# Building the interleaved expert table in device DRAM from the Pool queue during the prompt mixer phase, in place of a host-concatenated input

A Trainium2 kernel in raw Bass, reviewed for correctness before it was run.

## The reference

~~~python
import jax
import jax.numpy as jnp
from jax import lax
import numpy as np
D_MODEL = 1024
BATCH = 1
SEQ = 1024
DEPTH = 1
DEC_BATCH = 8
DEC_SEQ = 16
PAST_LEN = 256
CHUNK = 64
EPS = 1e-6
NEG_INF = -1e30
N_HEADS_A = 8
N_KV_A = 2
GROUP_A = N_HEADS_A // N_KV_A
HEAD_DIM_A = 64
WINDOW = 128
WIN_CHUNKS = WINDOW // CHUNK
BAND = (WIN_CHUNKS + 1) * CHUNK
N_HEADS_B = 4
DK_B = 128
DV_B = 256
Q_A = N_HEADS_A * HEAD_DIM_A
KV_A = N_KV_A * HEAD_DIM_A
Q_B = N_HEADS_B * DK_B
V_B = N_HEADS_B * DV_B
D_IN = Q_A + 2 * KV_A + 2 * Q_B + 2 * V_B + 2 * D_MODEL
SPLITS = (Q_A,
          Q_A + KV_A,
          Q_A + 2 * KV_A,
          Q_A + 2 * KV_A + Q_B,
          Q_A + 2 * KV_A + 2 * Q_B,
          Q_A + 2 * KV_A + 2 * Q_B + V_B,
          Q_A + 2 * KV_A + 2 * Q_B + 2 * V_B)
N_KEYS = 128
N_EXPERTS = N_KEYS * N_KEYS
PEER_HEADS = 8
PEER_QDIM = 256
PEER_HALF = PEER_QDIM // 2
PEER_TOPK = 16
PEER_BLOCK = 128
kernel_name = 'streaming_swa_retention_peer_step'
def rmsnorm(x, g):
    xf = x.astype(jnp.float32)
    y = xf * lax.rsqrt(jnp.mean(xf * xf, axis=-1, keepdims=True) + EPS)
    return y.astype(x.dtype) * g
def alibi_slopes():
    return 2.0 ** (-8.0 * jnp.arange(1, N_HEADS_A + 1, dtype=jnp.float32) / N_HEADS_A)
def retention_log_decay():
    return jnp.log1p(-(2.0 ** (-5.0 - jnp.arange(N_HEADS_B, dtype=jnp.float32))))
def project(h, w_in, b_gate):
    lead = h.shape[:-1]
    z = h @ w_in
    qa, ka, va, qb, kb, vb, rg, bg = jnp.split(z, SPLITS, axis=-1)
    ga, gb = jnp.split(bg + b_gate, 2, axis=-1)
    qa = qa.reshape(*lead, N_KV_A, GROUP_A, HEAD_DIM_A)
    ka = ka.reshape(*lead, N_KV_A, HEAD_DIM_A)
    va = va.reshape(*lead, N_KV_A, HEAD_DIM_A)
    qb = qb.reshape(*lead, N_HEADS_B, DK_B)
    kb = kb.reshape(*lead, N_HEADS_B, DK_B) * (DK_B ** -0.5)
    vb = vb.reshape(*lead, N_HEADS_B, DV_B)
    rg = rg.reshape(*lead, N_HEADS_B, DV_B)
    return qa, ka, va, qb, kb, vb, rg, ga, gb
def swa_attend(q, k, v, q_pos, k_pos, k_valid, sinks):
    s = jnp.einsum('...qkgd,...skd->...kgqs', q, k).astype(jnp.float32) * (HEAD_DIM_A ** -0.5)
    qp = q_pos[..., :, None]
    kp = k_pos[..., None, :]
    dist = jnp.abs(qp - kp).astype(jnp.float32)
    slopes = alibi_slopes().reshape(N_KV_A, GROUP_A, 1, 1)
    s = s - slopes * dist[..., None, None, :, :]
    qc = qp // CHUNK
    kc = kp // CHUNK
    allowed = k_valid[..., None, :] & (kc <= qc) & (kc >= qc - WIN_CHUNKS)
    s = jnp.where(allowed[..., None, None, :, :], s, NEG_INF)
    sink = sinks.astype(jnp.float32).reshape(N_KV_A, GROUP_A, 1, 1)
    m = jnp.maximum(jnp.max(s, axis=-1, keepdims=True), sink)
    p = jnp.exp(s - m)
    denom = jnp.sum(p, axis=-1, keepdims=True) + jnp.exp(sink - m)
    p = (p / denom).astype(v.dtype)
    return jnp.einsum('...kgqs,...skd->...qkgd', p, v)
def swa_prompt(qa, ka, va, sinks):
    b, s_len = ka.shape[:2]
    n_c = s_len // CHUNK
    q = qa.reshape(b, n_c, CHUNK, N_KV_A, GROUP_A, HEAD_DIM_A)
    pad = ((0, 0), (WIN_CHUNKS * CHUNK, 0), (0, 0), (0, 0))
    kp = jnp.pad(ka, pad).reshape(b, n_c + WIN_CHUNKS, CHUNK, N_KV_A, HEAD_DIM_A)
    vp = jnp.pad(va, pad).reshape(b, n_c + WIN_CHUNKS, CHUNK, N_KV_A, HEAD_DIM_A)
    k_band = jnp.concatenate([kp[:, j:j + n_c] for j in range(WIN_CHUNKS + 1)], axis=2)
    v_band = jnp.concatenate([vp[:, j:j + n_c] for j in range(WIN_CHUNKS + 1)], axis=2)
    q_pos = jnp.arange(s_len, dtype=jnp.int32).reshape(n_c, CHUNK)
    k_pos = (jnp.arange(n_c, dtype=jnp.int32)[:, None] - WIN_CHUNKS) * CHUNK + jnp.arange(BAND, dtype=jnp.int32)[None, :]
    o = swa_attend(q, k_band, v_band, q_pos, k_pos, k_pos >= 0, sinks)
    return o.reshape(b, s_len, Q_A), ka[:, s_len - WINDOW:], va[:, s_len - WINDOW:]
def swa_sample(qa, ka, va, cache_k, cache_v, sinks):
    b, n_new = ka.shape[:2]
    k_all = jnp.concatenate([cache_k.astype(ka.dtype), ka], axis=1)
    v_all = jnp.concatenate([cache_v.astype(va.dtype), va], axis=1)
    q_pos = PAST_LEN + jnp.arange(n_new, dtype=jnp.int32)
    k_pos = jnp.concatenate([PAST_LEN - WINDOW + jnp.arange(WINDOW, dtype=jnp.int32), q_pos])
    o = swa_attend(qa, k_all, v_all, q_pos, k_pos, k_pos >= 0, sinks)
    return o.reshape(b, n_new, Q_A), k_all[:, n_new:], v_all[:, n_new:]
def retention_chunk(q, k, v, state):
    n_len = q.shape[1]
    lg = retention_log_decay()
    n = jnp.arange(n_len, dtype=jnp.float32)
    diff = n[:, None] - n[None, :]
    intra = jnp.where(diff >= 0, jnp.exp(jnp.maximum(diff, 0.0) * lg[:, None, None]), 0.0)
    qf = q.astype(jnp.float32)
    kf = k.astype(jnp.float32)
    vf = v.astype(jnp.float32)
    st = state.astype(jnp.float32)
    scores = jnp.einsum('blhd,bmhd->bhlm', qf, kf) * intra
    o = jnp.einsum('bhlm,bmhv->blhv', scores, vf)
    o = o + jnp.einsum('blhd,bhdv->blhv', qf, st) * jnp.exp((n[:, None] + 1.0) * lg)[None, :, :, None]
    k_dec = kf * jnp.exp((n_len - 1.0 - n)[:, None] * lg)[None, :, :, None]
    new_state = jnp.exp(n_len * lg)[None, :, None, None] * st + jnp.einsum('blhd,blhv->bhdv', k_dec, vf)
    return o, new_state
def retention_prompt(qb, kb, vb):
    b, s_len = qb.shape[:2]
    n_c = s_len // CHUNK
    def to_chunks(a):
        return jnp.swapaxes(a.reshape(b, n_c, CHUNK, *a.shape[2:]), 0, 1)
    def step(carry, inp):
        qi, ki, vi = inp
        o, carry = retention_chunk(qi, ki, vi, carry)
        return carry, o
    s0 = jnp.zeros((b, N_HEADS_B, DK_B, DV_B), jnp.float32)
    s_fin, o = lax.scan(step, s0, (to_chunks(qb), to_chunks(kb), to_chunks(vb)))
    return jnp.swapaxes(o, 0, 1).reshape(b, s_len, N_HEADS_B, DV_B), s_fin
def retention_output(o, rg):
    mu = jnp.mean(o, axis=-1, keepdims=True)
    var = jnp.mean(jnp.square(o - mu), axis=-1, keepdims=True)
    on = ((o - mu) * lax.rsqrt(var + EPS)).astype(rg.dtype)
    y = on * jax.nn.silu(rg)
    return y.reshape(*y.shape[:-2], V_B)
def merge_branches(oa, ob, ga, gb, w_branch_a, w_branch_b, w_out):
    mix = jax.nn.sigmoid(ga) * (oa @ w_branch_a) + jax.nn.sigmoid(gb) * (ob @ w_branch_b)
    return mix @ w_out
def peer_ffn(h, w_q, sub_k1, sub_k2, expert_u, expert_v):
    lead = h.shape[:-1]
    ht = h.reshape(-1, D_MODEL)
    n_tok = ht.shape[0]
    n_blk = -(-n_tok // PEER_BLOCK)
    ht = jnp.pad(ht, ((0, n_blk * PEER_BLOCK - n_tok), (0, 0)))
    q = (ht @ w_q).reshape(-1, PEER_HEADS, PEER_QDIM)
    s1 = jnp.einsum('thd,nd->thn', q[..., :PEER_HALF], sub_k1).astype(jnp.float32)
    s2 = jnp.einsum('thd,nd->thn', q[..., PEER_HALF:], sub_k2).astype(jnp.float32)
    v1, i1 = lax.top_k(s1, PEER_TOPK)
    v2, i2 = lax.top_k(s2, PEER_TOPK)
    cand = (v1[..., :, None] + v2[..., None, :]).reshape(-1, PEER_HEADS, PEER_TOPK * PEER_TOPK)
    cidx = (i1[..., :, None] * N_KEYS + i2[..., None, :]).reshape(-1, PEER_HEADS, PEER_TOPK * PEER_TOPK)
    best, pos = lax.top_k(cand, PEER_TOPK)
    idx = jnp.take_along_axis(cidx, pos, axis=-1)
    gate = jax.nn.softmax(best, axis=-1).astype(h.dtype)
    def expert_block(args):
        hb, ib, gb = args
        u = jnp.take(expert_u, ib, axis=0)
        act = jax.nn.gelu(jnp.einsum('td,tkd->tk', hb, u))
        vrows = jnp.take(expert_v, ib, axis=0)
        return jnp.einsum('tk,tkd->td', gb * act, vrows)
    y = lax.map(expert_block, (ht.reshape(n_blk, PEER_BLOCK, D_MODEL),
                               idx.reshape(n_blk, PEER_BLOCK, PEER_HEADS * PEER_TOPK),
                               gate.reshape(n_blk, PEER_BLOCK, PEER_HEADS * PEER_TOPK)))
    return y.reshape(-1, D_MODEL)[:n_tok].reshape(*lead, D_MODEL)
def setup_inputs(seed: int = 0) -> dict:
    key = jax.random.key(seed)
    ks = jax.random.split(key, 20)
    f32 = jnp.float32
    def nrm(k, shape, scale):
        return jax.random.normal(k, shape, f32) * scale
    return {
        'x_prompt': nrm(ks[0], (BATCH, SEQ, D_MODEL), 1.0),
        'x_sample': nrm(ks[1], (DEC_BATCH, DEC_SEQ, D_MODEL), 1.0),
        'cache_swa_k': nrm(ks[2], (DEPTH, DEC_BATCH, WINDOW, N_KV_A, HEAD_DIM_A), 1.0),
        'cache_swa_v': nrm(ks[3], (DEPTH, DEC_BATCH, WINDOW, N_KV_A, HEAD_DIM_A), 1.0),
        'state_ret': nrm(ks[4], (DEPTH, DEC_BATCH, N_HEADS_B, DK_B, DV_B), 0.5),
        'norm_mix': 1.0 + nrm(ks[5], (DEPTH, D_MODEL), 0.01),
        'w_in': nrm(ks[6], (DEPTH, D_MODEL, D_IN), D_MODEL ** -0.5),
        'b_gate': nrm(ks[7], (DEPTH, 2 * D_MODEL), 0.02),
        'attn_sinks': nrm(ks[8], (DEPTH, N_HEADS_A), 0.5),
        'w_branch_a': nrm(ks[9], (DEPTH, Q_A, D_MODEL), Q_A ** -0.5),
        'w_branch_b': nrm(ks[10], (DEPTH, V_B, D_MODEL), V_B ** -0.5),
        'w_out': nrm(ks[11], (DEPTH, D_MODEL, D_MODEL), D_MODEL ** -0.5),
        'norm_ffn': 1.0 + nrm(ks[12], (DEPTH, D_MODEL), 0.01),
        'peer_w_q': nrm(ks[13], (DEPTH, D_MODEL, PEER_HEADS * PEER_QDIM), D_MODEL ** -0.5),
        'peer_sub_k1': nrm(ks[14], (DEPTH, N_KEYS, PEER_HALF), PEER_HALF ** -0.5),
        'peer_sub_k2': nrm(ks[15], (DEPTH, N_KEYS, PEER_HALF), PEER_HALF ** -0.5),
        'peer_u': nrm(ks[16], (DEPTH, N_EXPERTS, D_MODEL), D_MODEL ** -0.5),
        'peer_v': nrm(ks[17], (DEPTH, N_EXPERTS, D_MODEL), PEER_HEADS ** -0.5),
        'norm_final': 1.0 + nrm(ks[18], (D_MODEL,), 0.01),
    }
def reference(x_prompt, x_sample, cache_swa_k, cache_swa_v, state_ret,
              norm_mix, w_in, b_gate, attn_sinks, w_branch_a, w_branch_b, w_out,
              norm_ffn, peer_w_q, peer_sub_k1, peer_sub_k2, peer_u, peer_v, norm_final):
    xp = x_prompt
    xs = x_sample
    kp_rows, vp_rows, sp_fin, ks_rows, vs_rows, ss_fin = [], [], [], [], [], []
    for l in range(DEPTH):
        h = rmsnorm(xp, norm_mix[l])
        qa, ka, va, qb, kb, vb, rg, ga, gb = project(h, w_in[l], b_gate[l])
        oa, k_new, v_new = swa_prompt(qa, ka, va, attn_sinks[l])
        ob, s_new = retention_prompt(qb, kb, vb)
        ob = retention_output(ob, rg)
        xp = xp + merge_branches(oa, ob, ga, gb, w_branch_a[l], w_branch_b[l], w_out[l])
        xp = xp + peer_ffn(rmsnorm(xp, norm_ffn[l]), peer_w_q[l], peer_sub_k1[l], peer_sub_k2[l], peer_u[l], peer_v[l])
        kp_rows.append(k_new)
        vp_rows.append(v_new)
        sp_fin.append(s_new)
        h = rmsnorm(xs, norm_mix[l])
        qa, ka, va, qb, kb, vb, rg, ga, gb = project(h, w_in[l], b_gate[l])
        oa, k_new, v_new = swa_sample(qa, ka, va, cache_swa_k[l], cache_swa_v[l], attn_sinks[l])
        ob, s_new = retention_chunk(qb, kb, vb, state_ret[l])
        ob = retention_output(ob, rg)
        xs = xs + merge_branches(oa, ob, ga, gb, w_branch_a[l], w_branch_b[l], w_out[l])
        xs = xs + peer_ffn(rmsnorm(xs, norm_ffn[l]), peer_w_q[l], peer_sub_k1[l], peer_sub_k2[l], peer_u[l], peer_v[l])
        ks_rows.append(k_new)
        vs_rows.append(v_new)
        ss_fin.append(s_new)
    y_prompt = rmsnorm(xp, norm_final)
    y_sample = rmsnorm(xs, norm_final)
    return (y_prompt, y_sample,
            jnp.stack(kp_rows), jnp.stack(vp_rows), jnp.stack(sp_fin),
            jnp.stack(ks_rows), jnp.stack(vs_rows), jnp.stack(ss_fin))
_drawn_inputs = setup_inputs
def setup_inputs(seed=0):
    import zlib
    import numpy as np
    out = dict(_drawn_inputs(seed))
    spreads = {}
    factors = {'norm_mix': 3.317,
     'b_gate': 5.9,
     'attn_sinks': 33.064,
     'norm_ffn': 12.088,
     'norm_final': 33.398}
    for name, (base, spread) in spreads.items():
        noise = np.random.default_rng([zlib.crc32(name.encode()), seed]).standard_normal(out[name].shape)
        drawn = base * np.exp(spread * noise) if base else spread * noise
        out[name] = jnp.asarray(drawn.astype(out[name].dtype))
    for name, factor in factors.items():
        out[name] = (out[name] * factor).astype(out[name].dtype)
    return out
~~~

## The kernel before

This version passed the check below.

Parts that the change does not touch are left out, as marked.

~~~python
import math
from contextlib import ExitStack
import concourse.bass as bass
import numpy as np
from concourse import mybir
P = 128
D = 1024
KT = D // P
SEQ, DEC_B, DEC_S = 1024, 8, 16
NB = 1 + SEQ // P
CHUNK, WINDOW, EPS, NEG = 64, 128, 1e-6, -1e30
HA, KV, GRP, HD = 8, 2, 4, 64
HB, DK, DV = 4, 128, 256
QA, KA, VA, QB, KB, VB, RG, GA, GB, D_IN = (0, 512, 640, 768, 1280, 1792, 2816, 3840, 4864, 5888)
WT = 16
WC = D_IN // WT
NKEY, PH, TOPK = 128, 8, 16
NEXP = NKEY * NKEY
NK = PH * TOPK
RING = 16
LOW = -3.0e38
LOG_DECAY = [math.log1p(-(2.0 ** (-5.0 - h))) for h in range(HB)]
f32 = mybir.dt.float32
u32 = mybir.dt.uint32
ALU = mybir.AluOpType
ACT = mybir.ActivationFunctionType
AX = mybir.AxisListType
def shape_tables():
    q = np.arange(P)[:, None].astype(np.float64)
    slopes = 2.0 ** -(np.arange(HA) + 1.0)
    k = np.arange(2 * P)[None, :]
    dist = np.abs(P + q - k)
    seen = ((q < CHUNK) & (k < 3 * CHUNK)) | ((q >= CHUNK) & (k >= CHUNK))
    alibi = np.where(seen[:, None, :], -slopes[None, :, None] * dist[:, None, :], NEG)
    row = np.arange(P)
    ks = np.arange(WINDOW + DEC_S)[None, :]
    alibi_s = -slopes[row // DEC_S][:, None] * np.abs(WINDOW + (row % DEC_S)[:, None] - ks)
    lg = np.array(LOG_DECAY)
    m, n = np.arange(P)[:, None], np.arange(P)[None, :]
    intra = np.stack([np.where(n >= m, np.exp((n - m) * g), 0.0) for g in lg], 1) * DK ** -0.5
    same = (m // DEC_S) == (n // DEC_S)
    intra_s = intra * same[:, None, :]
    into = np.exp((np.arange(P) + 1.0)[None, :] * lg[:, None])
    into_s = np.exp((np.arange(P) % DEC_S + 1.0)[None, :] * lg[:, None])
    out = np.exp((P - 1.0 - np.arange(P))[:, None] * lg[None, :]) * DK ** -0.5
    out_s = np.exp((DEC_S - 1.0 - np.arange(P) % DEC_S)[:, None] * lg[None, :]) * DK ** -0.5
    out_s = out_s[:, None, :] * (np.arange(P)[:, None, None] // DEC_S == np.arange(DEC_B)[None, :, None])
    t = {
        "ident": np.eye(P), "alibi": alibi, "alibi_s": alibi_s, "intra": intra, "intra_s": intra_s,
        "into": np.broadcast_to(into[None], (P, HB, P)), "into_s": np.broadcast_to(into_s[None], (P, HB, P)),
        "out_dec": out, "out_dec_s": out_s, "iota16": np.broadcast_to(np.arange(TOPK)[None, :], (P, TOPK)),
    }
    return {n: np.ascontiguousarray(a.reshape(P, -1).astype(np.float32)) for n, a in t.items()}
class Steps:
    def __init__(self, eng, sem, base=0):
        self.eng, self.sem, self.base, self.n = eng, sem, base, 0
    def did(self, ins):
        ins.then_inc(self.sem, 1)
        self.n += 1
    def settle(self):
        self.eng.wait_ge(self.sem, self.base + self.n)
DVE_B = 2
DVE_C = 15
STEPS_C = 1 + (NB - 1) * DVE_B
def trunk_kernel(nc, t, o):
    V, S, G, T = nc.vector, nc.scalar, nc.gpsimd, nc.tensor
    ctx = ExitStack()
    with ctx:
        def sb(stack, name, shape, dt=f32):
            return stack.enter_context(nc.sbuf_tensor(name, shape, dt))
        def sem(name):
            return ctx.enter_context(nc.semaphore(name))
        def dram(name, shape, dt=f32):
            return nc.dram_tensor(name, shape, dt, kind="Internal").ap()
        z_d = dram("z_d", (NB * P, D_IN))
        x1_d = dram("x1_d", (NB * P, D))
        h2_d = dram("h2_d", (NB * P, D))
        idx_d = dram("idx_d", (NB * P, NK), u32)
        gate_d = dram("gate_d", (NB * P, NK))
        ps = ctx.enter_context(nc.psum_tensor("ps", [P, 8, 512], f32))
        ident = sb(ctx, "ident", [P, P])
        s_const = sem("s_const")
        def bank(b, n=1):
            return ps[:, b:b + n, :].rearrange("p b n -> p (b n)")
        def rows(ap, blk):
            return ap[bass.ds(blk * P, P), :] if not isinstance(blk, int) else ap[blk * P:(blk + 1) * P, :]
        s_xt, s_x, s_g, s_kv = sem("s_xt"), sem("s_x"), sem("s_g"), sem("s_kv")
        s_w = [sem(f"s_w{i}") for i in range(2)]
        s_ssq, s_ms, s_sq, s_rstd, s_xg = sem("s_ssq"), sem("s_ms"), sem("s_sq"), sem("s_rstd"), sem("s_xg")
        s_mm, s_zact = sem("s_mm"), sem("s_zact")
        s_zst = [sem(f"s_zst{i}") for i in range(2)]
        s_pool = sem("s_pool")
        AB = 8
        rstd = sb(ctx, "rstd", [P, NB])
        gm = sb(ctx, "gm", [P, KT])
        first = ctx.enter_context(ExitStack())
        Z = sb(first, "Z0", [P, D_IN])
        with ExitStack() as a:
            xg0 = sb(a, "xg0", [P, KT, P])
            xn = sb(a, "xn", [P, NB, D])
            w0 = sb(a, "w0", [P, 2, 2, KT, WC])
            ssq = sb(a, "ssq", [P, NB])
            junk = sb(a, "junk", [P, 2, D])
            with nc.Block() as block:
                @block.sync
                def _(sp):
                    sp.dma_start(gm[:], t["norm_mix"]).then_inc(s_g, 16)
                    sp.dma_start(xg0[:], t["x_t"][:, 0:P].rearrange("(k p) n -> p k n", p=P)).then_inc(s_xt, 16)
                    for p in range(WT // 2):
                        if p == 1:
                            sp.dma_start(xn[:], t["x"].rearrange("(b p) d -> p b d", p=P)).then_inc(s_x, 16)
                            sp.dma_start(ident[:], t["ident"]).then_inc(s_const, 16)
# ... lines 113 to 128 left out
                        S.activation(Z[:, n * WC:(n + 1) * WC], ps[:, n % AB, 0:WC], ACT.Copy, scale=rstd[:, 0:1]).then_inc(s_zact, 1)
                @block.vector
                def _(v):
                    v.wait_ge(s_g, 16)
                    v.wait_ge(s_xt, 16)
                    for k in range(KT):
                        V.tensor_scalar(xg0[:, k, :], xg0[:, k, :], gm[:, k:k + 1], None, ALU.mult).then_inc(s_xg, 1)
                    v.wait_ge(s_ssq, NB)
                    V.tensor_scalar(ssq[:], ssq[:], 1.0 / D, EPS, ALU.mult, ALU.add).then_inc(s_ms, 1)
                    v.wait_ge(s_sq, 1)
                    V.reciprocal(rstd[:], rstd[:]).then_inc(s_rstd, 1)
                @block.tensor
                def _(pe):
                    pe.wait_ge(s_xg, KT)
                    for n in range(WT):
                        p = n // 2
                        if n % 2 == 0:
                            pe.wait_ge(s_w[p % 2], 16 * (p // 2 + 1))
                        if n >= AB:
                            pe.wait_ge(s_zact, n - AB + 1)
                        for k in range(KT):
                            mm = T.matmul(ps[:, n % AB, 0:WC], xg0[:, k, :], w0[:, p % 2, n % 2, k, :],
                                          start=(k == 0), stop=(k == KT - 1))
                        mm.then_inc(s_mm, 1)
        names = ("z1 z1b z2 xld t1 qkv scores sm_s sm_m sm_mx sm_neg sm_d es exp den rden prob pt ptc oat "
                 "oatc st atm ro rok kvp stn stats var rs rstd yn silu ysil yt ytc ga gates ya mixa "
                 "mixb mix mixt mixtc wo x1 ssq2 ms2 sq2 r2 h2 x1st h2st keep kdec").split()
        s = {n: sem("b_" + n) for n in names}
        s_bw, s_bt, s_cache, s_stl, s_sto = sem("b_weights"), sem("b_tables"), sem("b_cache"), sem("b_state_in"), sem("b_state_out")
        s_copy, s_samp, s_wb, s_fin = sem("b_cache_copy"), sem("b_sample_tables"), sem("b_wb_wo"), sem("b_final_rows")
        s_zero, s_qm, s_kdm, s_sread, s_supd, s_smm = sem("b_zero"), sem("b_qm"), sem("b_kdm"), sem("b_sread"), sem("b_supd"), sem("b_smm")
        s_vstep, s_qbd, s_tab = sem("b_dve_step"), sem("b_qbd"), sem("b_prompt_tables")
        def block_buffers(b_, tag):
            return [sb(b_, n + tag, [P] + shape) for n, shape in (
                ("X", [D]),
                ("Pr", [HA, 2 * P]),
                ("PT", [HA, 2, P]),
                ("qbT", [HB, P]), ("kbT", [HB, P]), ("atm", [HB, P]), ("oaT", [GRP, P]), ("yn", [HB, DV]), ("yT", [KT, P]),
                ("bg", [2 * D]), ("gf", [D]), ("wa", [4, D]), ("sink", [HA]), ("mx", [HA]), ("ngm", [HA]), ("es", [HA]),
                ("rs", [HA]), ("stats", [HB, 6]), ("mv", [HB, 2]), ("sdv", [HB]), ("sm2", [4]))]
        with first as b_:
            X, Pr, PT, qbT, kbT, atm, oaT, yn, yT, bg, gf, wa, sink, mx, ngm, es, rs, stats, mv, sdv, sm2 = block_buffers(b_, "_s")
            sink_s = sb(b_, "sink_col", [P, 1])
            with ExitStack() as keys:
                kcT = sb(keys, "kcT", [P, DEC_B, WINDOW + DEC_S])
            HO = sb(b_, "HO_s", [P, D])
            sb(b_, "keys_rest", [P, DEC_B * (WINDOW + DEC_S) - D])
            vc = sb(b_, "vc", [P, DEC_B, P])
            vn = sb(b_, "vn", [DEC_S, DEC_B, P])
            qbd = sb(b_, "qbd", [P, DEC_B, P])
            alibi_s = sb(b_, "alibi_s", [P, WINDOW + DEC_S])
            intra_s = sb(b_, "intra_s", [P, HB, P])
            into_s = sb(b_, "into_s", [P, HB, P])
            out_s = sb(b_, "out_s", [P, DEC_B, HB])
            st_s = sb(b_, "st_s", [P, HB, DEC_B, DV])
            wb = sb(b_, "wb_s", [P, KT, D])
            with ExitStack() as masked:
                qm = sb(masked, "qm", [P, HB, DEC_B, P])
                kdm = sb(masked, "kdm", [P, DEC_B, HB, DK])
            wo = sb(b_, "wo_s", [P, KT, D])
            mixers, gates = [Z[:, 0:RG]], Z[:, RG:]
            def z(lo, n, half=0):
                return mixers[half][:, lo:lo + n] if lo < RG else gates[:, lo - RG:lo - RG + n]
            def load_mixers(sp, blk, half):
                sp.dma_start(mixers[half], rows(z_d[:, 0:RG], blk)).then_inc(s["z1b" if half else "z1"], 16)
            def wait_mixers(eng, blk, half):
                eng.wait_ge(s["z1b" if half else "z1"], 8 * (blk - half) + 16)
            def load_gates(sp, blk):
                sp.dma_start(gates, rows(z_d[:, RG:], blk)).then_inc(s["z2"], 16)
            def load_rows(sp, blk):
                sp.dma_start(X[:], rows(t["x"], blk)).then_inc(s["xld"], 16)
            def store_block(g, blk):
                g.wait_ge(s["x1"], blk + 1)
                g.sem_inc(s_pool, 1)
                g.dma_start(rows(x1_d, blk), X[:]).then_inc(s["x1st"], 16)
                g.wait_ge(s["h2"], blk + 1)
                g.sem_inc(s_pool, 1)
                g.dma_start(rows(h2_d, blk), HO[:]).then_inc(s["h2st"], 16)
            def pe_transposes(pe, blk, half=0):
                wait_mixers(pe, blk, half)
# ... lines 209 to 285 left out
            def dve_retention_norm(v, blk, b0, step):
# ... lines 287 to 290 left out
                step.settle()
                v.sem_inc(s["rok"], 1)
                for h in range(HB):
                    q = V.bn_aggr(mv[:, h, :], stats[:, h, :])
# ... lines 295 to 320 left out
            def dve_norm2(v, blk):
# ... lines 322 to 326 left out
                V.scalar_tensor_tensor(HO[:], X[:], sm2[:, 3:4], gf[:], ALU.mult, ALU.mult).then_inc(s["h2"], 1)
            with nc.Block() as block:
                @block.sync
                def _(sp):
                    sp.sem_inc(s["z1"], 16)
                    sp.sem_inc(s["z2"], 16)
                    sp.dma_start(z_d[0:P, KA:QB], z(KA, QB - KA)).then_inc(s_kv, 16)
                    sp.dma_start(kcT[:, :, 0:WINDOW], t["cache_kt"].rearrange("p (b w) -> p b w", b=DEC_B)).then_inc(s_cache, 16)
# ... lines 335 to 346 left out
                    sp.dma_start(wa[:], t["w_branch_a"].rearrange("(k p) n -> p k n", p=P)).then_inc(s_bw, 16)
                    sp.dma_start(wb[:], t["w_branch_b"].rearrange("(k p) n -> p k n", p=P)).then_inc(s_wb, 16)
                    for src, dst, lo in ((t["cache_k"], o["kc"], KA), (t["cache_v"], o["vc"], VA)):
                        r = dst.rearrange("(b w) c -> b w c", w=WINDOW)
# ... lines 351 to 353 left out
                    sp.wait_ge(s_smm, HB)
                    sp.dma_start(wo[:], t["w_out"].rearrange("(k p) n -> p k n", p=P)).then_inc(s_wb, 16)
                    for h in range(HB):
                        sp.wait_ge(s_supd, h + 1)
# ... lines 358 to 367 left out
                def _(pe):
# ... lines 369 to 400 left out
                    for h in range(HB):
                        if h == 1:
                            pe_gated_transposes(pe, 0)
                            pe.wait_ge(s_bw, 16 * 4)
                            pe.wait_ge(s_wb, 16)
                            pe_branches(pe, 0)
                        if h:
# ... lines 408 to 411 left out
                    pe_mix_transposes(pe, 0)
                    pe.wait_ge(s_wb, 32)
                    pe_output(pe, 0)
                @block.scalar
# ... lines 416 to 430 left out
                def _(v):
# ... lines 432 to 439 left out
                    v.wait_ge(s_samp, 64)
                    diag = bass.AP(tensor=qm[:].tensor, offset=qm[:].offset,
                                   ap=[list(qm[:].ap[0]), [DEC_B * P, HB], [P + DEC_S, DEC_B], [1, DEC_S]])
                    V.tensor_tensor(diag, bank(1).rearrange("p (h b n) -> p h b n", h=HB, b=DEC_B),
# ... lines 444 to 471 left out
                    dve_norm2(v, 0)
        c = {n: sem("c_" + n) for n in "hld ht hcp htc q qc qt qtc sc scc v1 cand b2 ab abf idxf idx gd ge gsum gr gate".split()}
        d = {n: sem("d_" + n) for n in "x1 nf freed gelu act wgt accz y ssq ms sq r yo yst ixl ixd pool gtc".split()}
        s_cw, s_cgate = sem("c_weights"), sem("c_carry")
        s_ring = [sem(f"d_ring{i}") for i in range(RING)]
        UG = NK // PH
        ORDER = [("u", 0)] + [x for g in range(1, PH) for x in (("u", g), ("v", g - 1))] + [("v", PH - 1)]
        USES = 2 * NK // RING
# ... lines 480 to 537 left out
        def pool_gathers(g, blk):
            g.wait_ge(d["ixd"], blk + 1)
            g.sem_inc(d["pool"], 1)
            for n in range(2 * NK):
                kind, grp = ORDER[n // UG]
                if n % 4 == 0:
                    g.wait_ge(d["freed"], 2 * NK * blk + n + 4)
                    g.sem_inc(d["pool"], 1)
                if (kind, n % UG) == ("u", 0) and grp == PH - 1:
                    g.wait_ge(d["ixl"], blk + 1)
                    g.sem_inc(d["pool"], 1)
                k = grp * UG + n % UG
                gather = g.indirect_dma_start(ring[:, n % RING, :], None, t["peer_u"] if kind == "u" else t["peer_v"],
                                              bass.IndirectOffsetOnAxis(ap=IXD[:, k:k + 1], axis=0))
                gather.then_inc(s_ring[n % RING], 16)
        def carry(v):
            v.sem_inc(s_cgate, 1)
        def dve_maxima(vals, src, lo, n, step):
            for i in range(n):
# ... lines 557 to 566 left out
        PARTS = 20
# ... lines 568 to 639 left out
        FIRST_PART = 7
        def dve_experts(v, blk, more):
# ... lines 642 to 645 left out
            for n in range(2 * NK):
# ... lines 647 to 659 left out
                if more and n == 2 * NK - UG // 2:
                    dve_hand_over_places(v, blk + 1)
                row = ring[:, n % RING, :]
                v.wait_ge(s_ring[n % RING], USES * 16 * blk + 16 * (n // RING + 1))
                if kind == "u":
                    V.tensor_tensor_reduce(out=row, in0=row, in1=H2[:], scale=1.0, scalar=0.0, op0=ALU.mult,
                                           op1=ALU.add, accum_out=DOT[:, k:k + 1]).then_inc(d["freed"], 1)
                    if n % UG == UG - 1:
                        v.wait_ge(d["freed"], 2 * NK * blk + RING + n + 1)
                        v.sem_inc(d["act"], 1)
                elif k < 2:
                    V.tensor_scalar(ACC[:, k], row, WG[:, k:k + 1], None, ALU.mult).then_inc(d["freed"], 1)
# ... lines 672 to 687 left out
        with ExitStack() as m:
            kt, io, H, hT, SC, VV, II, IF, CA, BV, BP, AU, AF, I12, IX, GT, GS, IXD, GD, DOT, GE, WG, nf, m4 = search_buffers(m, "_s")
            with ExitStack() as q_:
                wq = sb(q_, "wq_s", [P, KT, PH * 256])
                Q = sb(q_, "Q_s", [P, 16, P])
                qT = sb(q_, "qT_s", [P, 16, P])
            ring = sb(m, "ring_s", [P, RING, D])
            ACC = sb(m, "ACC_s", [P, 2, D])
            X1 = sb(m, "X1_s", [P, D])
            H2 = sb(m, "H2_s", [P, D])
            PB = NB - 1
# ... lines 699 to 702 left out
            GATES_AT, GELU_AT = 16, [24 + 11 * g for g in range(PH)]
            with nc.Block() as block:
                @block.sync
                def _(sp):
                    sp.dma_start(H[:], rows(h2_d, 0)).then_inc(c["hld"], 16)
                    load_search(sp)
                    for k in range(KT):
# ... lines 710 to 713 left out
                    for lo, hi in ((1, 4), (4, WT // 2)):
                        with sp.Fori(lo, hi) as i:
                            for p in range(2):
                                sp.wait_ge(s_mm, WT + PB * (2 * i + p - 1))
                                sp.dma_start(w[:, p].rearrange("p k c -> p (k c)"),
                                             t["w_in"][bass.ds((2 * i + p) * P, P), :]).then_inc(s_w[p], 16)
                        if lo == 1:
                            sp.wait_ge(c["sc"], 1)
                            sp.dma_start(X1[:], rows(x1_d, 0)).then_inc(d["x1"], 16)
                    sp.wait_ge(d["yo"], 1)
                    sp.dma_start(rows(o["y"], 0), X1[:]).then_inc(d["yst"], 16)
                    sp.wait_ge(d["yst"], 16)
                @block.tensor
                def _(pe):
# ... lines 728 to 730 left out
                    pe.wait_ge(s_xg, 2 * KT)
                    with pe.Fori(0, WT // 2) as i:
                        for n in range(2 * PB):
                            p, b = n // PB, n % PB
# ... lines 735 to 742 left out
                def _(act):
                    act.sem_inc(c["v1"], 1)
                    act.sem_inc(s_zact, AB)
                    act_keys_first(act, 0)
                    act_keys_second(act, 0)
# ... lines 748 to 764 left out
                def _(v):
                    v.sem_inc(c["scc"], 1)
                    v.sem_inc(d["gtc"], 1)
                    v.sem_inc(d["freed"], RING)
                    v.wait_ge(s_xt, 16 + 16 * KT)
                    for k in range(KT):
# ... lines 771 to 784 left out
        with ExitStack() as b_:
# ... lines 786 to 788 left out
            HO = sb(b_, "HO", [P, D])
# ... lines 790 to 900 left out
            with nc.Block() as block:
                @block.sync
                def _(sp):
                    load_mixers(sp, 1, 1)
                    sp.dma_start(outd[:], t["out_dec"]).then_inc(s_tab, 16)
                    sp.dma_start(into[:].rearrange("p h n -> p (h n)"), t["into"]).then_inc(s_tab, 16)
                    sp.dma_start(alibi[:].rearrange("p h n -> p (h n)"), t["alibi"]).then_inc(s_tab, 16)
                    sp.dma_start(intra[:].rearrange("p h n -> p (h n)"), t["intra"]).then_inc(s_tab, 16)
                    sp.dma_start(sink[:], t["sinks"].to_broadcast([P, HA])).then_inc(s_tab, 16)
                    sp.dma_start(bg[:], t["b_gate"].to_broadcast([P, 2 * D])).then_inc(s_tab, 16)
                    sp.dma_start(gf[:], t["norm_ffn"].to_broadcast([P, D])).then_inc(s_tab, 16)
                    load_gates(sp, 1)
                    sp.dma_start(wa[:], t["w_branch_a"].rearrange("(k p) n -> p k n", p=P)).then_inc(s_wb, 16)
                    sp.dma_start(wb[:], t["w_branch_b"].rearrange("(k p) n -> p k n", p=P)).then_inc(s_wb, 16)
                    sp.dma_start(wo[:], t["w_out"].rearrange("(k p) n -> p k n", p=P)).then_inc(s_wb, 16)
                    for src, dst in ((KA, o["kp"]), (VA, o["vp"])):
                        sp.dma_start(dst, z_d[(NB - 1) * P:, src:src + P]).then_inc(s_copy, 16)
                    load_mixers(sp, 2, 0)
                    with sp.Fori(1, NB // 2) as pair:
                        for half in range(2):
                            blk = 2 * pair + half
                            sp.wait_ge(s["mixt"], blk)
                            load_gates(sp, blk)
                            sp.wait_ge(s["keep"], blk)
                            sp.wait_ge(s["stn"], blk)
                            load_mixers(sp, blk + 1, 1 - half)
                    sp.wait_ge(s["mixt"], NB - 1)
                    load_gates(sp, NB - 1)
                    sp.wait_ge(s["stn"], NB)
                    sp.dma_start(o["sp"].rearrange("(h p) v -> p h v", p=DK), st[:]).then_inc(s_sto, 16)
                    sp.wait_ge(s_sto, 16 * HB + 16)
                    sp.wait_ge(s_copy, 16 * 6)
                @block.gpsimd
                def _(g):
                    load_rows(g, 1)
                    with g.Fori(2, NB) as blk:
                        store_block(g, blk - 1)
                        g.wait_ge(s["x1st"], 16 * blk)
                        g.sem_inc(s_pool, 1)
                        g.wait_ge(s["h2st"], 16 * blk)
                        g.sem_inc(s_pool, 1)
                        load_rows(g, blk)
                    store_block(g, NB - 1)
                    g.wait_ge(s["x1st"], 16 * NB)
                    g.wait_ge(s["h2st"], 16 * NB)
                @block.tensor
                def _(pe):
                    pe_block(pe, 1, 1, False)
                    pe.wait_ge(s_wb, 16 * 5)
                    with pe.Fori(1, NB // 2) as pair:
                        for half in range(2):
                            pe_block(pe, 2 * pair + half, half, True)
                    pe_block(pe, NB - 1, 0, True)
                    pe_gated_transposes(pe, NB - 1)
                    pe_branches(pe, NB - 1)
                    pe_mix_transposes(pe, NB - 1)
                    pe_output(pe, NB - 1)
                @block.scalar
                def _(act):
                    act_block(act, 1, 1, False)
                    with act.Fori(1, NB // 2) as pair:
                        for half in range(2):
                            act_block(act, 2 * pair + half, half, True)
                    act_block(act, NB - 1, 0, True)
                    act_gate(act, NB - 1)
                    act_gated(act, NB - 1)
                    act_sigmoids(act, NB - 1)
                    act_mix(act, NB - 1)
                    act_norm2(act, NB - 1)
                @block.vector
                def _(v):
                    V.memset(kaT[:, 0], 0.0)
                    V.memset(va[:, 0], 0.0)
                    V.memset(alibi_c[:], NEG).then_inc(s["keep"], 1)
                    V.memset(st[:], 0.0).then_inc(s["stn"], 1)
                    v.wait_ge(s_tab, 16 * 7)
                    dve_block(v, 1, 1, False)
                    with v.Fori(1, NB // 2) as pair:
                        for half in range(2):
                            dve_block(v, 2 * pair + half, half, True)
# ... lines 981 to 985 left out
        RS = 8
        GK = 2
        GR, DR = 8, 4
        e = {n: c[n] for n in "hld ht htc q qc qt qtc sc v1 scc hcp".split()}
        e |= {n: d[n] for n in "gelu gtc ixd ixl y ssq ms sq r yo yst x1 nf".split()}
        e |= {"dot": d["act"], "gdi": d["wgt"], "diag": d["accz"], "free": d["freed"], "h3": sem("e_h3")}
        BEFORE = {"hld": 16, "ht": 1, "htc": 1, "q": 4, "qc": 2, "qt": 1, "qtc": 2, "sc": 1, "v1": 2, "scc": 2, "hcp": 1, "gelu": PH,
                  "gtc": 2, "ixd": 1, "ixl": 1, "y": 1, "ssq": 1, "ms": 1, "sq": 1, "r": 1, "yo": 1, "yst": 16, "x1": 16, "nf": 16,
                  "dot": PH, "gdi": PH, "diag": 1 + GR, "free": RING + 2 * NK, "h3": 0, "ring": 16 * USES, "step": STEPS_C + DVE_C}
        KEYS_H, KEYS_Q, KEYS_T, KEYS_S = 0, 12, 48, 68
        HALVES = 25
        DVE_P = 20
        with ExitStack() as m:
            kt, io, H, hT, SC, VV, II, IF, CA, BV, BP, AU, AF, I12, IX, GT, GS, IXD, GD, DOT, GE, WG, nf, m4 = search_buffers(m, "_p")
            wq = sb(m, "wq", [P, KT, PH * 256])
            Q = sb(m, "Q", [P, 16, P])
            qT = sb(m, "qT", [P, 16, P])
            ring = sb(m, "ring", [P, RS, 2 * D])
            ACC = sb(m, "ACC", [P, D])
            X1 = sb(m, "X1", [P, D])
# ... lines 1006 to 1043 left out
            def pe_values(pe, blk, later):
                for k in range(NK):
# ... lines 1046 to 1048 left out
                    for n in range(2):
                        mm = T.matmul(bank(6 + n), dg[:, k % DR, :], ring[:, k % RS, D + n * 512:D + (n + 1) * 512],
                                      start=(k == 0), stop=(k == NK - 1))
                    mm.then_inc(e["free"], 1)
# ... lines 1053 to 1216 left out
            def dve_values(v, blk, before, more):
# ... lines 1218 to 1220 left out
                for k in range(NK):
                    row = ring[:, k % RS, 0:D]
                    v.wait_ge(s_ring[k % RS], BEFORE["ring"] + 16 * (NK // RS) * (blk - 1) + 16 * (k // RS + 1))
                    V.tensor_tensor_reduce(out=row, in0=row, in1=H2[:], scale=1.0, scalar=0.0, op0=ALU.mult,
                                           op1=ALU.add, accum_out=DOT[:, k:k + 1]).then_inc(e["dot"], 1)
# ... lines 1226 to 1242 left out
            with nc.Block() as block:
                @block.sync
                def _(sp):
                    sp.dma_start(H[:], rows(h2_d, 1)).then_inc(e["hld"], 16)
                    sp.dma_start(H3[:], rows(h2_d, 1)).then_inc(e["h3"], 16)
                    load_search(sp)
                    sp.dma_start(nf[:], t["norm_final"].to_broadcast([P, D])).then_inc(e["nf"], 16)
                    sp.dma_start(X1[:], rows(x1_d, 1)).then_inc(e["x1"], 16)
                    sp.wait_ge(e["ht"], BEFORE["ht"] + 1)
                    sp.dma_start(H[:], rows(h2_d, 2)).then_inc(e["hld"], 16)
                    def load_keys(blk):
                        sp.wait_ge(e["ht"], BEFORE["ht"] + blk - 1)
                        sp.dma_start(H[:], rows(h2_d, blk)).then_inc(e["hld"], 16)
                    def load_next(blk):
                        sp.wait_ge(e["hcp"], BEFORE["hcp"] + blk - 1)
                        sp.dma_start(H3[:], rows(h2_d, blk)).then_inc(e["h3"], 16)
                    def turn_over(blk):
                        sp.wait_ge(e["yo"], BEFORE["yo"] + blk)
                        sp.dma_start(rows(o["y"], blk), X1[:]).then_inc(e["yst"], 16)
                        sp.wait_ge(e["yst"], BEFORE["yst"] + 16 * blk)
                        sp.dma_start(X1[:], rows(x1_d, blk + 1)).then_inc(e["x1"], 16)
                    load_keys(3)
                    load_next(2)
                    with sp.Fori(2, NB - 2) as blk:
                        load_keys(blk + 2)
                        load_next(blk + 1)
# ... lines 1269 to 1272 left out
                    sp.wait_ge(e["yo"], BEFORE["yo"] + NB - 1)
                    sp.dma_start(rows(o["y"], NB - 1), X1[:]).then_inc(e["yst"], 16)
                    sp.wait_ge(e["yst"], BEFORE["yst"] + 16 * (NB - 1))
                @block.tensor
                def _(pe):
# ... lines 1278 to 1280 left out
                    pe_values(pe, 1, 3)
                    with pe.Fori(2, NB - 2) as blk:
                        pe_values(pe, blk, blk + 2)
                    pe_values(pe, NB - 2, None)
                    pe_values(pe, NB - 1, None)
                @block.scalar
                def _(act):
                    act_keys_alone(act, 1)
                    act_gates(act, 1)
                    act_keys_alone(act, 2)
                    act_values(act, 1, None, 2, 3)
                    with act.Fori(2, NB - 2) as blk:
                        act_values(act, blk, blk - 1, blk + 1, blk + 2)
                    act_values(act, NB - 2, NB - 3, NB - 1, None)
                    act_values(act, NB - 1, NB - 2, None, None)
                    act_square(act, NB - 1)
                    act_root(act, NB - 1)
                @block.vector
                def _(v):
                    v.sem_inc(e["diag"], GR)
                    v.wait_ge(s_cw, 32 * (KT + 3))
                    v.wait_ge(e["nf"], BEFORE["nf"] + 16)
                    step = Steps(v, s_vstep, BEFORE["step"])
                    for part in range(HALVES):
                        dve_search(part, v, 1, step)
                    assert step.n == DVE_P, step.n
                    dve_hand_first(v, 1)
                    dve_hand_last(v, 1)
                    dve_values(v, 1, None, 2)
                    with v.Fori(2, NB - 2) as blk:
                        dve_values(v, blk, blk - 1, blk + 1)
                    dve_values(v, NB - 2, NB - 3, NB - 1)
                    dve_values(v, NB - 1, NB - 2, None)
                    dve_sum(v, NB - 1)
                    dve_mean(v, NB - 1)
                    dve_out(v, NB - 1)
                @block.gpsimd
                def _(g):
                    with g.Fori(1, NB) as blk:
                        g.wait_ge(e["ixd"], BEFORE["ixd"] + blk)
                        g.sem_inc(d["pool"], 1)
                        for n in range(NK):
                            if n % GK == 0:
                                g.wait_ge(e["free"], BEFORE["free"] + NK * (blk - 1) + n + GK - RS)
                                g.sem_inc(d["pool"], 1)
                            if n == NK - UG:
                                g.wait_ge(e["ixl"], BEFORE["ixl"] + blk)
                                g.sem_inc(d["pool"], 1)
                            g.indirect_dma_start(ring[:, n % RS, :], None, t["peer_uv"],
                                                 bass.IndirectOffsetOnAxis(ap=IXD[:, n:n + 1], axis=0)).then_inc(s_ring[n % RS], 16)
def kernel(**inputs):
    import concourse.bacc as bacc
    from concourse.bass_utils import run_bass_kernel_spmd
    i = {n: np.asarray(a) for n, a in inputs.items()}
    x = np.concatenate([i["x_sample"].reshape(P, D), i["x_prompt"].reshape(SEQ, D)], 0)
    pair = [h for j in range(GRP) for h in (j, GRP + j)]
    w_in = i["w_in"][0]
    w_in = np.concatenate([w_in[:, :HA * HD].reshape(D, HA, HD)[:, pair].reshape(D, HA * HD), w_in[:, HA * HD:]], 1)
    sinks = i["attn_sinks"][0]
    a = {
        "x": x, "x_t": x.T,
        "w_in": w_in.reshape(KT, P, WT, WC).transpose(2, 1, 0, 3).reshape(WT * P, KT * WC),
        "norm_mix": i["norm_mix"][0].reshape(KT, P).T,
        "b_gate": i["b_gate"], "norm_ffn": i["norm_ffn"], "norm_final": i["norm_final"].reshape(1, D),
        "sinks": sinks.reshape(1, HA), "sinks_rows": np.repeat(sinks, DEC_S).reshape(P, 1),
        "cache_kt": i["cache_swa_k"].reshape(DEC_B * WINDOW, P).T,
        "cache_k": i["cache_swa_k"].reshape(DEC_B * WINDOW, P), "cache_v": i["cache_swa_v"].reshape(DEC_B * WINDOW, P),
        "state": i["state_ret"].reshape(DEC_B * HB * DK, DV),
        "w_branch_a": i["w_branch_a"][0].reshape(HA, HD, D)[pair].reshape(HA * HD, D),
        "w_branch_b": i["w_branch_b"][0], "w_out": i["w_out"][0],
        "peer_w_q": i["peer_w_q"][0], "sub_k1t": i["peer_sub_k1"][0].T, "sub_k2t": i["peer_sub_k2"][0].T,
        "peer_u": i["peer_u"][0], "peer_v": i["peer_v"][0],
        "peer_uv": np.concatenate([i["peer_u"][0], i["peer_v"][0]], 1),
    } | shape_tables()
    outs = {"y": (NB * P, D), "kp": (WINDOW, P), "vp": (WINDOW, P), "sp": (HB * DK, DV),
            "kc": (DEC_B * WINDOW, P), "vc": (DEC_B * WINDOW, P), "ss": (DEC_B * HB * DK, DV)}
    nc = bacc.Bacc("TRN2", target_bir_lowering=False, num_devices=1)
    arrays, t, o = {}, {}, {}
    for n, v in a.items():
        arrays[f"in_{n}"] = np.ascontiguousarray(v)
        t[n] = nc.dram_tensor(f"in_{n}", v.shape, mybir.dt.from_np(v.dtype), kind="ExternalInput").ap()
    for n, shape in outs.items():
        o[n] = nc.dram_tensor(f"out_{n}", shape, f32, kind="ExternalOutput").ap()
    trunk_kernel(nc, t, o)
    r = run_bass_kernel_spmd(nc, [arrays], core_ids=[0]).results[0]
    g = {n: r[f"out_{n}"] for n in outs}
    return (g["y"][P:].reshape(1, SEQ, D), g["y"][:P].reshape(DEC_B, DEC_S, D),
            g["kp"].reshape(1, 1, WINDOW, KV, HD), g["vp"].reshape(1, 1, WINDOW, KV, HD), g["sp"].reshape(1, 1, HB, DK, DV),
            g["kc"].reshape(1, DEC_B, WINDOW, KV, HD), g["vc"].reshape(1, DEC_B, WINDOW, KV, HD), g["ss"].reshape(1, DEC_B, HB, DK, DV))
~~~

## The change

The prompt experts gather one row holding both `peer_u` and `peer_v`, which the host used to supply as the concatenated input `peer_uv`. This version builds that table on the device, in an internal DRAM tensor `uv_d`. The Pool queue copies it in 128-row pieces while the prompt mixers run, 16 pieces per block, starting behind the branch weight loads. The last phase waits for the whole table before its first gather.

~~~diff
--- before.py
+++ after.py
@@ -16,8 +16,9 @@
 WC = D_IN // WT
 NKEY, PH, TOPK = 128, 8, 16
 NEXP = NKEY * NKEY
 NK = PH * TOPK
+TABLE_PER = NEXP // P // (NB - 1)
 RING = 16
 LOW = -3.0e38
 LOG_DECAY = [math.log1p(-(2.0 ** (-5.0 - h))) for h in range(HB)]
 f32 = mybir.dt.float32
@@ -76,8 +77,9 @@
         x1_d = dram("x1_d", (NB * P, D))
         h2_d = dram("h2_d", (NB * P, D))
         idx_d = dram("idx_d", (NB * P, NK), u32)
         gate_d = dram("gate_d", (NB * P, NK))
+        uv_d = dram("uv_d", (NEXP, 2 * D))
         ps = ctx.enter_context(nc.psum_tensor("ps", [P, 8, 512], f32))
         ident = sb(ctx, "ident", [P, P])
         s_const = sem("s_const")
         def bank(b, n=1):
@@ -157,8 +159,14 @@
         s_bw, s_bt, s_cache, s_stl, s_sto = sem("b_weights"), sem("b_tables"), sem("b_cache"), sem("b_state_in"), sem("b_state_out")
         s_copy, s_samp, s_wb, s_fin = sem("b_cache_copy"), sem("b_sample_tables"), sem("b_wb_wo"), sem("b_final_rows")
         s_zero, s_qm, s_kdm, s_sread, s_supd, s_smm = sem("b_zero"), sem("b_qm"), sem("b_kdm"), sem("b_sread"), sem("b_supd"), sem("b_smm")
         s_vstep, s_qbd, s_tab = sem("b_dve_step"), sem("b_qbd"), sem("b_prompt_tables")
+        s_uv = sem("b_uv_table")
+        def pool_table(g, blk):
+            with g.Fori(0, TABLE_PER) as i:
+                part = (blk - 1) * TABLE_PER + i
+                g.dma_start(uv_d[bass.ds(part * P, P), 0:D], rows(t["peer_u"], part)).then_inc(s_uv, 16)
+                g.dma_start(uv_d[bass.ds(part * P, P), D:], rows(t["peer_v"], part)).then_inc(s_uv, 16)
         def block_buffers(b_, tag):
             return [sb(b_, n + tag, [P] + shape) for n, shape in (
                 ("X", [D]),
                 ("Pr", [HA, 2 * P]),
@@ -932,15 +940,19 @@
                     sp.wait_ge(s_copy, 16 * 6)
                 @block.gpsimd
                 def _(g):
                     load_rows(g, 1)
+                    g.wait_ge(s_wb, 16 * 3)
+                    g.sem_inc(s_pool, 1)
                     with g.Fori(2, NB) as blk:
+                        pool_table(g, blk - 1)
                         store_block(g, blk - 1)
                         g.wait_ge(s["x1st"], 16 * blk)
                         g.sem_inc(s_pool, 1)
                         g.wait_ge(s["h2st"], 16 * blk)
                         g.sem_inc(s_pool, 1)
                         load_rows(g, blk)
+                    pool_table(g, NB - 1)
                     store_block(g, NB - 1)
                     g.wait_ge(s["x1st"], 16 * NB)
                     g.wait_ge(s["h2st"], 16 * NB)
                 @block.tensor
@@ -1315,8 +1327,10 @@
                     dve_mean(v, NB - 1)
                     dve_out(v, NB - 1)
                 @block.gpsimd
                 def _(g):
+                    g.wait_ge(s_uv, 32 * (NEXP // P))
+                    g.sem_inc(d["pool"], 1)
                     with g.Fori(1, NB) as blk:
                         g.wait_ge(e["ixd"], BEFORE["ixd"] + blk)
                         g.sem_inc(d["pool"], 1)
                         for n in range(NK):
@@ -1325,9 +1339,9 @@
                                 g.sem_inc(d["pool"], 1)
                             if n == NK - UG:
                                 g.wait_ge(e["ixl"], BEFORE["ixl"] + blk)
                                 g.sem_inc(d["pool"], 1)
-                            g.indirect_dma_start(ring[:, n % RS, :], None, t["peer_uv"],
+                            g.indirect_dma_start(ring[:, n % RS, :], None, uv_d,
                                                  bass.IndirectOffsetOnAxis(ap=IXD[:, n:n + 1], axis=0)).then_inc(s_ring[n % RS], 16)
 def kernel(**inputs):
     import concourse.bacc as bacc
     from concourse.bass_utils import run_bass_kernel_spmd
@@ -1349,9 +1363,8 @@
         "w_branch_a": i["w_branch_a"][0].reshape(HA, HD, D)[pair].reshape(HA * HD, D),
         "w_branch_b": i["w_branch_b"][0], "w_out": i["w_out"][0],
         "peer_w_q": i["peer_w_q"][0], "sub_k1t": i["peer_sub_k1"][0].T, "sub_k2t": i["peer_sub_k2"][0].T,
         "peer_u": i["peer_u"][0], "peer_v": i["peer_v"][0],
-        "peer_uv": np.concatenate([i["peer_u"][0], i["peer_v"][0]], 1),
     } | shape_tables()
     outs = {"y": (NB * P, D), "kp": (WINDOW, P), "vp": (WINDOW, P), "sp": (HB * DK, DV),
             "kc": (DEC_B * WINDOW, P), "vc": (DEC_B * WINDOW, P), "ss": (DEC_B * HB * DK, DV)}
     nc = bacc.Bacc("TRN2", target_bir_lowering=False, num_devices=1)
~~~

## The check

The check is the build for the chip, then a run in the instruction-level simulator with its race detector on. The run must end, and the outputs must be finite and agree with the reference within bounds. The ways it can end:

A. it passes
B. a data race: two accesses to the same memory (SBUF, PSUM or DRAM) that nothing orders, a PSUM bank conflict among them
C. a semaphore race: a wait that different increments can meet, or an increment or clear that is not ordered with a wait and can change what the wait sees
D. deadlock or hang: instructions wait on each other for ever, whether the build finds the cycle, the simulator stops, or the run times out
E. NaN or inf turns up in an output or on the way
F. wrong values: finite, but they differ from the reference by more than the check allows
G. a read of memory that was never written or still holds another tile's data, or an access out of bounds
H. the build refuses the kernel: no space, an operand or instruction that the hardware rules do not allow, or a check of the builder such as low-precision accumulation
I. the chip stops the program with an error

## The review, before the run

**Table coverage.** `TABLE_PER` is 16384 / 128 / 8 = 16. The outer loop runs `blk` = 2..8 and calls `pool_table(g, blk - 1)`, so `part` is `(blk - 2) * 16 + i`, which covers 0..111. The final `pool_table(g, NB - 1)` gives 112..127. Every row is written once, with `0:D` from `peer_u` and `D:` from `peer_v`. This matches the old concatenation and the halves of `ring` that `dve_values` and `pe_values` read. No index leaves the table and no row is left unwritten.

**Table writes against gathers.** 128 parts × 2 copies × 16 gives 4096 on `s_uv`. The only wait is `g.wait_ge(s_uv, 32 * (NEXP // P))`, also 4096, on the engine that issues the gathers. Many copies share this semaphore, but the wait asks for the full total, so every copy has landed by then. The copies go DRAM to DRAM, so SBUF reuse between phases does not concern them. The sample phase still gathers from `peer_u` and `peer_v`, and both sides there are reads.

**Expressions and loops.** `112 + i` and products of loop values resemble the existing `WT + PB * (2 * i + p - 1)`. A loop nested in a loop is not seen elsewhere in the visible code, and neither is an offset built from two loop registers. That is a modest build risk. `rows` takes its dynamic branch because `part` is not an int.

**Pool queue order.** Each trip now puts 32 copies ahead of `store_block`. That delays the store but makes no cycle, since the copies wait on nothing. The `x1st` and `h2st` counts are unchanged. At 9 descriptors per engine per copy, a trip adds 288 per engine, with no sign of overflow.

**The new start gate.** This is the place that deserves the least trust:

`g.wait_ge(s_wb, 16 * 3)`

The sample phase leaves `s_wb` at 32: one load of `wb`, then one of `wo`, whose wait is `pe.wait_ge(s_wb, 32)`. The prompt phase's sync queue then issues `wa`, `wb` and `wo` back to back, each with `.then_inc(s_wb, 16)` and no wait between them. The total becomes 80, and PE waits for exactly that: `pe.wait_ge(s_wb, 16 * 5)`.

The Pool gate asks for 48, one load's worth out of three in flight. Any of the three can supply it, and so can a mixture of their partial increments. The Trainium skill's page "DMA: Bandwidth & Descriptors" says that completions on one issuing engine are not FIFO, and that two in-flight transfers on one semaphore can satisfy a wait meant for the first. Issue order on the sync queue therefore does not settle which load met the wait. The two remaining increments are unordered with it.

No data depends on this gate. The table copies touch neither `wa`, `wb` nor `wo`, so the values stay right whichever load finishes first. A detector that checks semaphore use on its own terms still has cause to report it.

The visible earlier code avoids this shape. Grouped loads are awaited in full (`s_tab` at 16 * 7, `s_bw` at 16 * 4, `s_copy` at 16 * 6). Loads awaited singly have their own semaphore (`z1` and `z1b`, the two `s_w`, each `s_ring`). In the sample phase, `wo` is issued only after `sp.wait_ge(s_smm, HB)`. PE's `pe.wait_ge(s_wb, 16)` sits at `h == 1`, so it appears to be past by then. A gate at `16 * 5` would have been unambiguous.

**Numerics.** The fp32 copies are exact and the gathered row has the same shape and dtype, so no drift is expected.

**Chances.** A 27%, B 3%, C 58%, D 4%, E 1%, F 1%, G 1%, H 4%, I 1%.

Forecast: C

## The result

The version failed with a semaphore race.

~~~text
SemaphoreRace: Pool (I-3316) waits for semaphore $179 b_wb_wo >= 48, which can be met by SP (I-3253) (incremented it to 48) and also by SP (I-3255) (incremented it to 80): on hardware the wait may pass after either.
~~~

## The repair

A later version passed the same check. Against the failing version:

~~~diff
--- before.py
+++ after.py
@@ -935,19 +935,19 @@
                     sp.wait_ge(s["mixt"], NB - 1)
                     load_gates(sp, NB - 1)
                     sp.wait_ge(s["stn"], NB)
                     sp.dma_start(o["sp"].rearrange("(h p) v -> p h v", p=DK), st[:]).then_inc(s_sto, 16)
                     sp.wait_ge(s_sto, 16 * HB + 16)
                     sp.wait_ge(s_copy, 16 * 6)
                 @block.gpsimd
                 def _(g):
                     load_rows(g, 1)
-                    g.wait_ge(s_wb, 16 * 3)
+                    g.wait_ge(s_wb, 16 * 5)
                     g.sem_inc(s_pool, 1)
                     with g.Fori(2, NB) as blk:
                         pool_table(g, blk - 1)
                         store_block(g, blk - 1)
                         g.wait_ge(s["x1st"], 16 * blk)
                         g.sem_inc(s_pool, 1)
                         g.wait_ge(s["h2st"], 16 * blk)
                         g.sem_inc(s_pool, 1)
                         load_rows(g, blk)
~~~

## Why

The fault is the start gate that the change puts on the Pool queue:

`g.wait_ge(s_wb, 16 * 3)`

`s_wb` carries five loads over two phases. In the sample phase the sync queue loads `wb` and then `wo`, each with `.then_inc(s_wb, 16)`, and `pe.wait_ge(s_wb, 32)` consumes both. The prompt phase therefore starts with the semaphore at 32.

In the prompt phase the sync queue issues three loads in consecutive lines, `wa`, `wb` and `wo`, again each with `.then_inc(s_wb, 16)`. No wait stands between them. In issue order the total goes 32, 48, 64, 80.

The gate asks for 48, which is 32 plus one load's worth, while three loads are in flight. Issue order makes `wa` the load that reaches 48, but nothing makes the loads complete in that order. If `wo` lands first, its 16 lifts 32 to 48 and the gate opens.

The message says this: the wait for `b_wb_wo >= 48` "can be met by SP (I-3253) (incremented it to 48) and also by SP (I-3255) (incremented it to 80)". The totals, and ids that lie two apart, fit the three consecutive loads: the increment to 48 is the first, `wa`, and the one to 80 is the last, `wo`. The message does not name the load that brings 64; by the same arithmetic it could meet the wait too.

PE waits on the same semaphore in the same phase without the ambiguity: `pe.wait_ge(s_wb, 16 * 5)`. That asks for all 80, so no single completion can stand in for another.

The repair changes one line, `16 * 3` to `16 * 5`. All five loads must now have landed before Pool goes on, so the value is reached with the same set of completions, whatever their order. The later version passed the same check.

This removes the race rather than hiding it, because the set of completions behind the wait is now fixed. It protects no buffer, though. `pool_table` reads `peer_u` and `peer_v` and writes `uv_d`, and none of the three loads touches those. What changes is when the table copies may start: behind all three weight loads instead of behind whichever met the wait.

The rest of the change has nothing to do with the failure and stands unaltered in the passing version. That covers `TABLE_PER`, `uv_d`, the nested `Fori` in `pool_table`, the final `pool_table(g, NB - 1)`, the wait `g.wait_ge(s_uv, 32 * (NEXP // P))`, the gather from `uv_d` and the removal of `peer_uv`. The `s_uv` wait is the useful contrast: many copies share that semaphore, but the wait asks for their full total of 4096.

Two things are not settled. No run shows the cost of the later start. Removing the gate, or giving `wa` a semaphore of its own, would also take away the ambiguous wait; neither was run.

## On a chip

By the code, the output values should be safe on a chip, since no data depends on the gate and what would vary is the start time of the table copies and of the Pool work behind them. The ambiguity itself is real there: the Trainium skill's page "DMA: Bandwidth & Descriptors" says that completions from one issuing engine are not FIFO and that transfers sharing a semaphore can together fill a wait meant for one of them. No run on a chip is shown.

## The review in hindsight

The review was right in both letter and line. The deciding step was to carry the semaphore's value across the phase boundary: "The sample phase leaves `s_wb` at 32", then three loads take it to 80, and "The Pool gate asks for 48, one load's worth out of three in flight." The tool's totals of 48 and 80 match that count.

The second step that mattered was to keep two questions apart. The review noted that "No data depends on this gate", and still held that a detector "that checks semaphore use on its own terms" could object. Taking harmless data as proof of a pass would have led to letter A.

Its remark that "A gate at `16 * 5` would have been unambiguous" is the repair that later passed. The build risk it raised over the nested loop and the offset from two loop values did not come about, since the same code passes after the repair. No real flaw shows.

## What to carry to other kernels

When a change adds a wait on an existing DMA semaphore, carry the semaphore's value in from the earlier phases and list every increment that can be in flight at the wait. If several loads issued without a wait between them share the semaphore, wait for their full total or give the awaited load its own semaphore, because issue order on one queue does not order completions. A wait that only paces work and guards no buffer is held to the same rule by this check.
